# Decoder layer: latent attention, memory attention, gated convolution, feed-forward, final norm

A Trainium2 kernel in Tile, and a series of changes to it. Each change is traced through the code, then its result is given.

The kernel runs one layer on 256 tokens and 2048 features. `nc.sync` loads weights into three `raw` buffers. ScalarE and VectorE split each weight into float32r `hi` and `lo` halves, and TensorE multiplies these with split activations into eight PSUM banks (five `mmps`, three `atps`). Activations live in 2 KB tiles of the tag "slot", and the token factor `rs` of the first norm is applied after the projections. Attention heads are generators that `advance` interleaves with the `qx` projections and `gated_conv`. The down projection runs in two groups of 22 feature chunks, partly through `Two`, whose `fast` forms a 2×2 block product from seven products. Tile places every semaphore and hands a slot on when the last reader of its tile is done.

## The inputs

The reference program's inputs, by name, type and shape:

~~~text
x: float32 [1, 256, 2048]
mem: float32 [1, 256, 2048]
positions: int32 [1, 256]
mix_norm: float32 [1, 2048]
w_in: float32 [1, 2048, 11328]
q_norm: float32 [1, 512]
w_uq: float32 [1, 512, 1536]
kv_norm: float32 [1, 512]
w_ukv: float32 [1, 512, 2048]
w_o_mla: float32 [1, 1024, 2048]
conv_w: float32 [1, 3, 1024]
w_out_conv: float32 [1, 1024, 2048]
mem_norm: float32 [1, 2048]
w_mem_kv: float32 [1, 2048, 2048]
w_o_mem: float32 [1, 1024, 2048]
gate_bias: float32 [1, 6144]
w_o: float32 [1, 2048, 2048]
ffn_norm: float32 [1, 2048]
w_up: float32 [1, 2048, 11264]
ffn_conv_w: float32 [1, 3, 11264]
w_down: float32 [1, 5632, 2048]
final_norm: float32 [2048]
~~~

## The kernel

This version passes the check below.

~~~python
import math
from contextlib import ExitStack
import numpy as np
import concourse.bass as bass
import concourse.tile as tile
from concourse import mybir
from concourse._compat import with_exitstack
from concourse.masks import make_identity
F32 = mybir.dt.float32
F32R = mybir.dt.float32r
I32 = mybir.dt.int32
AF = mybir.ActivationFunctionType
ALU = mybir.AluOpType
AX = mybir.AxisListType
PSUM = bass.MemoryType.PSUM
P = 128
D = 2048
T = 256
KC = D // P
QL = 512
HEADS = 8
NOPE = 128
ROPE = 64
VD = 128
CW = 1024
XH = 4
XD = 256
FF = 5632
NFF = FF // P
NG = 2
GF = NFF // NG
EPS = 1e-6
WB = 2048
COLS = {}
_n = 0
for _name, _w in (
    ("mix", KC), ("mem", KC), ("qn", 4), ("kvn", 4), ("ffn", KC),
    ("cw", 3 * 8), ("invf", 1), ("sign", 1),
):
    COLS[_name] = _n
    _n += _w
NCOLS = _n
def _parts(c, bits, n):
    out = []
    for _ in range(n - 1):
        m, e = math.frexp(c)
        part = math.ldexp(round(math.ldexp(m, bits)), e - bits)
        out.append(part)
        c -= part
    out.append(c)
    return [float(np.float32(x)) for x in out]
TWO_PI = 2.0 * math.pi
WAKE = 6
NW = D // 512
KEPT = 10
FAST = (1, 3, 5, 7)
STEPS = "r - k0 v0 - q0 0 1 2 3 k1 v1 q1 4 5 - 6 - 7 -"
STEP = 4096.0
COARSE = _parts(TWO_PI * STEP, 7, 5)
FINE = _parts(TWO_PI, 11, 4)
MAGIC = 12582912.0
OUT_SHAPE = (2, P, D)
PI_IN = 3.1415925
@with_exitstack
def tile_kernel(ctx: ExitStack, tc: tile.TileContext, a, out):
    nc = tc.nc
    ctx.enter_context(nc.allow_low_precision(reason="float32r halves hold float32 exactly"))
    const = ctx.enter_context(tc.tile_pool(name="const", bufs=1))
    raws = ctx.enter_context(tc.tile_pool(name="raws", bufs=3))
    his = ctx.enter_context(tc.tile_pool(name="his", bufs=3))
    los = ctx.enter_context(tc.tile_pool(name="los", bufs=3))
    slots = ctx.enter_context(tc.tile_pool(name="slots", bufs=56))
    tmp = ctx.enter_context(tc.tile_pool(name="tmp", bufs=2))
    tiny = ctx.enter_context(tc.tile_pool(name="tiny", bufs=2))
    mmps = ctx.enter_context(tc.tile_pool(name="mmps", bufs=5, space=PSUM))
    atps = ctx.enter_context(tc.tile_pool(name="atps", bufs=3, space=PSUM))
    def f32(ap):
        return ap.bitcast(F32)
    def slot(name, dtype=F32):
        return slots.tile([P, 2 * T], dtype, tag="slot", name=name)
    def half(t, i):
        return t[:, i * T : (i + 1) * T]
    def temp(name):
        tag, bufs = {"hl": ("hl", 2), "t": ("t", 3), "s": ("s", 2)}.get(name, ("w", 4))
        w = 2 * T if tag == "w" else T
        return tmp.tile([P, w], F32, tag=tag, name=name, bufs=bufs)[:, 0:T]
    def wide(name):
        return tmp.tile([P, 2 * T], F32, tag="w", name=name, bufs=4)
    cols = const.tile([P, NCOLS], F32, name="cols")
    taps = const.tile([P, 6 * NFF], F32, name="taps")
    x0 = slot("xr")
    nc.scalar.dma_start(x0[:, 0:T], a["xT"][:, 0:T])
    nc.scalar.dma_start(cols, a["cols"])
    def col(name, i=0):
        if name == "fcw":
            return taps[:, i : i + 1]
        c = COLS[name] + i
        return cols[:, c : c + 1]
    ident = const.tile([P, P], F32, name="ident")
    make_identity(nc, ident)
    ones = const.tile([P, P], F32, name="ones")
    nc.gpsimd.memset(ones, 1.0)
    mhalf = const.tile([P, 2], F32, name="mhalf")
    nc.gpsimd.memset(mhalf, -0.5)
    begun = const.tile([P, 2], F32, name="begun")
    nc.scalar.activation(begun, mhalf, AF.Square)
    def load(src, n=WB, pieces=1):
        raw = raws.tile([P, WB], F32, tag="raw", name="raw")
        w = n // pieces
        for i in range(pieces):
            s = slice(i * w, (i + 1) * w)
            nc.sync.dma_start(raw[:, s], src[:, s])
            yield raw
    def split_pieces(raw, n=WB, pieces=4):
        hi = his.tile([P, WB], F32R, tag="hi", name="hi")
        lo = los.tile([P, WB], F32R, tag="lo", name="lo")
        w = n // pieces
        for i in range(pieces):
            s = slice(i * w, (i + 1) * w)
            nc.scalar.activation(hi[:, s], raw[:, s], AF.Copy)
            nc.vector.tensor_tensor(lo[:, s], raw[:, s], f32(hi[:, s]), op=ALU.subtract)
            yield hi, lo
    def halves(raw, n=WB, pieces=1):
        for hi, lo in split_pieces(raw, n, pieces):
            pass
        return hi, lo
    def block(src, n=WB, pieces=1):
        for raw in load(src, n, pieces):
            pass
        return halves(raw, n, pieces)
    def psum(pool=mmps, tag="mm"):
        return pool.tile([P, 2 * T], F32, tag=tag, name="ps")
    def mm(hi, lo, off, xs):
        ps = psum()
        acc(ps, hi, lo, off, xs, True, True)
        return ps
    def acc(ps, hi, lo, off, xs, first, final):
        n = len(xs)
        ks = [slice(off + k * P, off + (k + 1) * P) for k in range(n)]
        whole = n - 1 if final else n
        for k in range(whole):
            nc.tensor.matmul(ps, hi[:, ks[k]], xs[k], start=first and k == 0, stop=False)
        for k in range(n):
            nc.tensor.matmul(ps[:, 0:T], lo[:, ks[k]], xs[k][:, 0:T], start=False, stop=False)
        for k in range(whole, n):
            nc.tensor.matmul(ps, hi[:, ks[k]], xs[k], start=False, stop=True)
    def chunk(ps, hi, lo, o, x, first, final):
        w = slice(o, o + P)
        if first:
            nc.tensor.matmul(ps[:, 0:T], hi[:, w], x[:, 0:T], start=True, stop=False)
            nc.tensor.matmul(ps[:, T:], hi[:, w], x[:, T:], start=False, stop=False)
        elif not final:
            nc.tensor.matmul(ps, hi[:, w], x, start=False, stop=False)
    def low(ps, hi, lo, o, x, first, final):
        w = slice(o, o + P)
        nc.tensor.matmul(ps[:, 0:T], lo[:, w], x[:, 0:T], start=False, stop=False)
        if final:
            nc.tensor.matmul(ps, hi[:, w], x, start=False, stop=True)
    def total(ps):
        hl = temp("hl")
        nc.scalar.activation(hl, ps[:, T:], AF.Copy)
        t = temp("t")
        nc.vector.tensor_tensor(t, ps[:, 0:T], hl, op=ALU.add)
        return t
    def split(dst, src, gain=None):
        w = dst.shape[1] // 2
        if gain is None:
            nc.scalar.activation(dst[:, 0:w], src, AF.Copy)
            nc.vector.tensor_tensor(dst[:, w:], src, f32(dst[:, 0:w]), op=ALU.subtract)
        else:
            nc.scalar.activation(dst[:, 0:w], src, AF.Copy, scale=gain)
            nc.vector.scalar_tensor_tensor(
                dst[:, w:], src, gain, f32(dst[:, 0:w]), op0=ALU.mult, op1=ALU.subtract
            )
    def scaled(p1, by, name, gain=None):
        t = temp("t")
        nc.vector.tensor_tensor(t, p1, by, op=ALU.mult)
        d = slot(name, F32R)
        split(d, t, gain)
        return d
    def square_sum(sq, t, first):
        if first:
            nc.scalar.activation(sq, t, AF.Square)
        else:
            s = temp("s")
            nc.scalar.activation(s, t, AF.Square)
            nc.vector.tensor_tensor(sq, sq, s, op=ALU.add)
    def feature_sums(sq):
        ps = atps.tile([P, 2 * T], F32, tag="at", name="psm")
        for h in range(2):
            nc.tensor.matmul(
                ps[:, h : h + 1], sq[:, h * P : (h + 1) * P], ones[:, 0:1], start=True, stop=True
            )
        return ps[:, 0:2]
    def rsqrt(e, name):
        r = const.tile([P, 2], F32, name=name + "r")
        nc.gpsimd.tensor_tensor(r, e, mhalf, op=ALU.pow)
        return r
    def norm_factor(sq, n, name):
        e = tiny.tile([P, 2], F32, tag=name + "e", name=name + "e")
        nc.vector.tensor_scalar(e, feature_sums(sq), 1.0 / n, EPS, op0=ALU.mult, op1=ALU.add)
        return rsqrt(e, name)
    def spread(r, dst=None):
        ps = atps.tile([P, 2 * T], F32, tag="at", name="pss")
        for h in range(2):
            dg = tmp.tile([P, P], F32, tag="dg", name="dg")
            nc.vector.tensor_scalar(dg, ident, r[:, h : h + 1], None, op0=ALU.mult)
            nc.tensor.matmul(ps[:, h * P : (h + 1) * P], ones, dg, start=True, stop=True)
        if dst is None:
            return ps[:, 0:T]
        nc.scalar.activation(dst, ps[:, 0:T], AF.Copy)
        return dst
    class Tokens:
        def __init__(self, src, gain, name):
            self.src, self.gain, self.name = src, gain, name
            self.raw, self.xs = [], []
        def load(self, n):
            i = len(self.raw)
            t = self.raw[-1][0] if i % 2 else slot("xr")
            o = (i % 2) * T
            nc.sync.dma_start(t[:, o : o + n * T], self.src[:, i * T : (i + n) * T])
            self.raw += [(t, (i + j) % 2) for j in range(n)]
        def split(self, i):
            d = slot(f"{self.name}{i}", F32R)
            split(d, half(*self.raw[i]), col(self.gain, i))
            self.xs.append(d)
    def square(tok, k):
        square_sum(memsq, half(*tok.raw[k]), k == 0)
    win = iter(range(a["win"].shape[0]))
    def wblock(pieces=1):
        return block(a["win"][next(win)], pieces=pieces)
    wake = psum(atps, "at")
    for i in range(WAKE):
        nc.tensor.matmul(wake[:, 0:P], ones, ident, start=True, stop=True)
    tok = Tokens(a["xT"], "mix", "h")
    tok.raw.append((x0, 0))
    xs = tok.xs
    wl = [load(a["wkv"][b], pieces=4) for b in range(3)]
    for i in range(4):
        raw = next(wl[0])
        if i < 3:
            tok.load(1)
        wl[0] = wl[0] if i < 3 else raw
    for b in range(1, 3):
        for i in range(4):
            if i % 2 == 0:
                tok.load(2)
            raw = next(wl[b])
        wl[b] = raw
    for i in range(2):
        tok.load(2)
    nc.sync.dma_start(taps, a["taps"])
    first = [psum(atps, "at") for _ in range(2)] + [psum() for _ in range(2)]
    for b in range(4):
        raw = wl[b] if b < 3 else next(load(a["wkv"][b]))
        parts = split_pieces(raw)
        for k in range(4 * b, 4 * b + 4):
            tok.split(k)
            hi, lo = next(parts)
            for part in (chunk, low):
                for i in range(4):
                    part(first[i], hi, lo, (4 * (k % 4) + i) * P, xs[k], k == 0, k == KC - 1)
    def latent(p1, z, sq, gain, i):
        split(z, p1, col(gain, i))
        square_sum(sq, p1, i == 0)
    mem = Tokens(a["memT"], "mem", "m")
    ms = mem.xs
    zkv = [slot(f"zkv{i}", F32R) for i in range(4)]
    zq = [slot(f"zq{i}", F32R) for i in range(4)]
    kvsq, qsq, memsq = (half(slot("sq"), 0) for _ in range(3))
    for i in range(4):
        latent(total(first[i]), zkv[i], kvsq, "kvn", i)
    for i in range(4):
        latent(total(mm(*wblock(2 if i == 0 else 1), 0, xs)), zq[i], qsq, "qn", i)
        for _ in range(2):
            mem.load(2)
        for k in range(4 * i, 4 * i + 4):
            mem.split(k)
            square(mem, k)
    def token_factor():
        st = const.tile([P, 2], F32, name="xst")
        for h in range(2):
            for raw in load(a["xr"][h]):
                nc.scalar.activation(raw, raw, AF.Square, accum_out=st[:, h : h + 1])
            yield
        nc.vector.tensor_scalar(st, st, 1.0 / D, EPS, op0=ALU.mult, op1=ALU.add)
        rs = rsqrt(st, "x")
        rsb = spread(rs, const.tile([P, T], F32, name="rsb"))
        rs2 = const.tile([P, 2], F32, name="rs2")
        nc.vector.tensor_tensor(rs2, rs, rs, op=ALU.mult)
        rs2b = const.tile([P, T], F32, name="rs2b")
        nc.vector.tensor_tensor(rs2b, rsb, rsb, op=ALU.mult)
        yield rs, rsb, rs2, rs2b
    def latent_factor(sq, name, scale):
        e = tiny.tile([P, 2], F32, tag=name + "e", name=name + "e")
        nc.vector.scalar_tensor_tensor(
            e, feature_sums(sq), 1.0 / QL, rs2, op0=ALU.mult, op1=ALU.mult
        )
        nc.vector.tensor_scalar(e, e, EPS, None, op0=ALU.add)
        f = const.tile([P, 2], F32, name=name + "f")
        nc.vector.scalar_tensor_tensor(f, rsqrt(e, name), scale, rs, op0=ALU.mult, op1=ALU.mult)
        return f
    kx = []
    pend = []
    own = token_factor()
    mb = slot("mb")
    for i in range(8):
        pend.append(mm(*block(a["wmk"][i]), 0, ms))
        if i == 1:
            spread(norm_factor(memsq, D, "m"), half(mb, 0))
        if i >= 1:
            for ps in pend:
                kx.append(scaled(total(ps), half(mb, 0), f"kx{len(kx)}"))
            pend = []
        if i in (4, 6):
            next(own)
    rs, rsb, rs2, rs2b = next(own)
    def values(src, n, nblk, xs, name):
        ps = [psum() for _ in range(2)]
        for b in range(nblk):
            hi, lo = block(src[n * nblk + b])
            for k in range(4):
                x = xs[b * 4 + k]
                s = slice(k * 512, (k + 1) * 512)
                start, stop = b + k == 0, b == nblk - 1 and k == 3
                for h in range(2):
                    xh = x[:, h * P : (h + 1) * P]
                    xl = x[:, T + h * P : T + (h + 1) * P]
                    nc.tensor.matmul(ps[h], xh, hi[:, s], start=start, stop=False)
                    nc.tensor.matmul(ps[h], xh, lo[:, s], start=False, stop=False)
                    nc.tensor.matmul(ps[h], xl, hi[:, s], start=False, stop=stop)
        vs = []
        for h in range(2):
            vh, vl = slot(f"{name}h{n}{h}", F32R), slot(f"{name}l{n}{h}", F32R)
            nc.scalar.activation(vh, ps[h], AF.Copy)
            nc.vector.tensor_tensor(vl, ps[h], f32(vh), op=ALU.subtract)
            vs.append((vh, vl))
        return vs
    vx = []
    fb = const.tile([P, 2 * T], F32, name="fb")
    for n in range(2):
        vx.append(values(a["wmv"], n, 4, ms, "vx"))
        f = latent_factor(*((kvsq, "kv", 1.0), (qsq, "q", (NOPE + ROPE) ** -0.5))[n])
        spread(f, half(fb, n))
    pos = half(slot("pos", I32), 0)
    nc.scalar.dma_start(pos, a["pos"])
    ang = temp("ang")
    nc.vector.tensor_copy(ang, pos)
    nc.vector.tensor_scalar(ang, ang, col("invf"), None, op0=ALU.mult)
    for unit, parts in ((TWO_PI * STEP, COARSE), (TWO_PI, FINE)):
        n = temp("n")
        nc.vector.tensor_scalar(n, ang, 1.0 / unit, MAGIC, op0=ALU.mult, op1=ALU.add)
        nc.vector.tensor_scalar(n, n, MAGIC, None, op0=ALU.subtract)
        for c in parts:
            nc.vector.scalar_tensor_tensor(ang, n, -c, ang, op0=ALU.mult, op1=ALU.add)
    nc.vector.tensor_scalar(ang, ang, PI_IN, -PI_IN, op0=ALU.min, op1=ALU.max)
    rot = slot("rot")
    cos, sin = half(rot, 0), half(rot, 1)
    neg = temp("neg")
    nc.vector.tensor_scalar(neg, ang, -1.0, None, op0=ALU.mult)
    nc.vector.tensor_tensor(neg, neg, ang, op=ALU.max)
    nc.vector.tensor_scalar(neg, neg, -1.0, math.pi / 2, op0=ALU.mult, op1=ALU.add)
    nc.scalar.activation(sin, ang, AF.Sin)
    nc.scalar.activation(cos, neg, AF.Sin)
    nc.vector.tensor_scalar(sin, sin, col("sign"), None, op0=ALU.mult)
    def rope(x, w):
        sw = slot("sw")
        for q in range(4):
            o = q ^ 1
            nc.scalar.dma_start(
                sw[q * 32 : (q + 1) * 32, 0 : w * T], x[o * 32 : (o + 1) * 32, 0 : w * T]
            )
        for i in range(w):
            nc.vector.tensor_tensor(half(x, i), half(x, i), cos, op=ALU.mult)
            nc.vector.tensor_tensor(half(sw, i), half(sw, i), sin, op=ALU.mult)
            nc.vector.tensor_tensor(half(x, i), half(x, i), half(sw, i), op=ALU.add)
    def products(q, k):
        return [(q[:, 0:T], k[:, 0:T]), (q[:, T:], k[:, 0:T]), (q[:, 0:T], k[:, T:])]
    def attend(terms, row, vslices, name, res):
        ps = atps.tile([P, 2 * T], F32, tag="at", name="pss")
        for h in range(2):
            for i, (q, k) in enumerate(terms):
                nc.tensor.matmul(
                    half(ps, h), q[:, h * P : (h + 1) * P], k, start=i == 0, stop=i == len(terms) - 1
                )
        nm = tiny.tile([P, 2], F32, tag="nm", name="nm")
        nc.vector.tensor_reduce(
            nm, ps.rearrange("p (h k) -> p h k", h=2), axis=AX.X, op=ALU.max, negate=True
        )
        sm = tiny.tile([P, 2], F32, tag="sm", name="sm")
        p = slot("p")
        for h in range(2):
            nc.scalar.activation(
                half(p, h), half(ps, h), AF.Exp, bias=nm[:, h : h + 1], accum_out=sm[:, h : h + 1]
            )
        rc = tiny.tile([P, 2], F32, tag="rc", name="rc")
        nc.vector.reciprocal(rc, sm)
        for h in range(2):
            nc.vector.scalar_tensor_tensor(
                half(p, h), half(p, h), rc[:, h : h + 1], row, op0=ALU.mult, op1=ALU.mult
            )
        yield
        pst = atps.tile([P, 2 * T], F32, tag="at", name="pst")
        for c in range(2):
            for h in range(2):
                o = c * T + h * P
                nc.tensor.transpose(
                    pst[:, o : o + P], p[:, h * T + c * P : h * T + (c + 1) * P], ident
                )
        ph, pl = slot("ph", F32R), slot("pl", F32R)
        nc.scalar.activation(ph, pst, AF.Copy)
        nc.vector.tensor_tensor(pl, pst, f32(ph), op=ALU.subtract)
        yield
        for j, v in enumerate(vslices):
            po = atps.tile([P, 2 * T], F32, tag="at", name="po")
            for c, (vh, vl) in enumerate(v):
                nc.tensor.matmul(po[:, 0:T], vh, half(ph, c), start=c == 0, stop=False)
                nc.tensor.matmul(po[:, 0:T], vl, half(ph, c), start=False, stop=False)
                nc.tensor.matmul(po[:, 0:T], vh, half(pl, c), start=False, stop=c == 1)
            o = slot(f"{name}{j}", F32R)
            split(o, po[:, 0:T])
            res.append(o)
    oa, om = [], []
    kn, qn, qr, vn = {}, {}, {}, {}
    def latent_head(h):
        e = half(qr[h // 2], h % 2)
        c = slice((h % 4) * P, (h % 4 + 1) * P)
        return attend(
            products(qn[h], kn[h]) + [(e, krs[:, 0:T]), (e, krs[:, T:])], half(fb, 0),
            [[(vh[:, c], vl[:, c]) for vh, vl in vn[h // 4]]], f"oa{h}_", oa,
        )
    def memory_head(h):
        vsl = []
        for j in range(2):
            c = slice((h % 2) * T + j * P, (h % 2) * T + (j + 1) * P)
            vsl.append([(vh[:, c], vl[:, c]) for vh, vl in vx[h // 2]])
        return attend(
            products(qx[2 * h], kx[2 * h]) + products(qx[2 * h + 1], kx[2 * h + 1]), half(mb, 0),
            vsl, f"om{h}_", om,
        )
    flying = []
    def advance(start=None):
        for g in list(flying):
            if next(g, 0) == 0:
                flying.remove(g)
        if start is not None:
            next(start)
            flying.append(start)
    raw = next(load(a["wkr"], KC * ROPE))
    wk = his.tile([P, WB], F32R, tag="hi", name="wk")
    wk4 = wk.rearrange("p (k h c) -> p k h c", k=KC, h=2)
    raw3 = raw[:, 0 : KC * ROPE].rearrange("p (k c) -> p k c", k=KC)
    nc.scalar.activation(wk4[:, :, 0, :], raw3, AF.Copy)
    nc.vector.tensor_tensor(wk4[:, :, 1, :], raw3, f32(wk4[:, :, 0, :]), op=ALU.subtract)
    ps = psum()
    for k, x in enumerate(xs):
        nc.tensor.matmul(ps, wk[:, k * P : (k + 1) * P], x, start=k == 0, stop=k == KC - 1)
    both = total(ps)
    qx = []
    for i in range(8):
        qx.append(scaled(total(mm(*wblock(), 0, xs)), rsb, f"qx{i}", XD**-0.5))
        if i == 0:
            fold = tmp.tile([P, P], F32, tag="dg", name="fold")
            for h in range(2):
                nc.vector.tensor_tensor(
                    fold[:, 64 * h : 64 * h + 64], ident[:, 0:64], ident[:, 64:], op=ALU.add
                )
            ps = atps.tile([P, 2 * T], F32, tag="at", name="psk")
            nc.tensor.matmul(ps[:, 0:T], fold, both, start=True, stop=True)
            kr = slot("kr")
            nc.vector.tensor_tensor(half(kr, 0), ps[:, 0:T], rsb, op=ALU.mult)
            rope(kr, 1)
            krs = slot("krs", F32R)
            split(krs, half(kr, 0))
        advance(memory_head(i // 2) if i % 2 == 1 else None)
    def conv(x, dst, w, wi, wn):
        nc.scalar.activation(dst, x, AF.Copy, scale=col(w, wn + wi))
        nc.vector.scalar_tensor_tensor(
            dst[:, 1:T], x[:, 0 : T - 1], col(w, wi), dst[:, 1:T], op0=ALU.mult, op1=ALU.add
        )
        nc.vector.scalar_tensor_tensor(
            dst[:, 0 : T - 1], x[:, 1:T], col(w, 2 * wn + wi), dst[:, 0 : T - 1],
            op0=ALU.mult, op1=ALU.add,
        )
    yc = []
    def gated_conv():
        for i in range(8):
            v = temp("cv")
            ps = mm(*wblock(), 0, xs)
            nc.scalar.activation(v, ps[:, T:], AF.Copy)
            nc.vector.tensor_tensor(v, ps[:, 0:T], v, op=ALU.add)
            yield
            nc.vector.tensor_tensor(v, total(mm(*wblock(), 0, xs)), v, op=ALU.mult)
            nc.vector.tensor_tensor(v, v, rs2b, op=ALU.mult)
            u = temp("u")
            conv(v, u, "cw", i, 8)
            yield
            t = temp("t")
            nc.vector.tensor_tensor(t, total(mm(*wblock(), 0, xs)), rsb, op=ALU.mult)
            nc.vector.tensor_tensor(u, u, t, op=ALU.mult)
            y = slot(f"yc{i}", F32R)
            split(y, u)
            yc.append(y)
            yield
    def keys(b):
        hi, lo = block(a["wuk"][b])
        for i in range(4):
            kn[4 * b + i] = scaled(total(mm(hi, lo, i * 4 * P, zkv)), half(fb, 0), f"kn{4 * b + i}")
    def queries(b):
        hi, lo = block(a["wuq"][b])
        for i in range(4):
            qn[4 * b + i] = scaled(total(mm(hi, lo, i * 4 * P, zq)), half(fb, 1), f"qn{4 * b + i}")
    def rotary_queries():
        hi, lo = block(a["wuq"][2])
        for i in range(2):
            q = slot("qr")
            for j in range(2):
                p1 = total(mm(hi, lo, (2 * i + j) * 4 * P, zq))
                nc.vector.tensor_tensor(half(q, j), p1, half(fb, 1), op=ALU.mult)
            rope(q, 2)
            lows = slot("ql", F32R)
            for j in range(2):
                d = slot(f"qr{2 * i + j}", F32R)
                for e in range(2):
                    r, o = (slice(64 * n, 64 * n + 64) for n in (e, 1 - e))
                    x, low = half(q, j)[r], half(lows, j)[r]
                    nc.scalar.activation(half(d, e)[r], x, AF.Copy)
                    nc.vector.tensor_tensor(low, x, f32(half(d, e)[r]), op=ALU.subtract)
                    nc.gpsimd.dma_start(half(d, e)[o], low)
                qr[2 * i + j] = d
    gc = gated_conv()
    next(gc)
    advance()
    def latent_values(n):
        vn[n] = values(a["wuv"], n, 1, zkv, "vn")
    jobs = {"r": rotary_queries}
    for b in range(2):
        jobs.update({
            f"k{b}": lambda b=b: keys(b),
            f"v{b}": lambda b=b: latent_values(b),
            f"q{b}": lambda b=b: queries(b),
        })
    for step in STEPS.split():
        next(gc, None)
        if step in jobs:
            jobs[step]()
        advance(latent_head(int(step)) if step.isdigit() else None)
    for _ in gc:
        advance()
    while flying:
        advance()
    assert len(oa) == HEADS and len(om) == 2 * XH and len(yc) == 8
    def project(src, n, xs, hook=None):
        ps = [psum() for _ in range(2)]
        per = WB // 512
        for b in range(0, len(xs), per):
            cnt = min(per, len(xs) - b)
            hi, lo = block(src[n][:, b * 512 : (b + cnt) * 512], n=cnt * 512)
            for k in range(cnt):
                if hook is not None and b + k == len(xs) - 4:
                    hook()
                for h in range(2):
                    multiply(ps[h], xs[b + k], h, hi, lo, k, b + k == 0, b + k == len(xs) - 1)
        return ps
    def multiply(ps, x, h, hi, lo, k, first, final):
        xh, xl = x[:, h * P : (h + 1) * P], x[:, T + h * P : T + (h + 1) * P]
        s = slice(k * 512, (k + 1) * 512)
        nc.tensor.matmul(ps, xh, hi[:, s], start=first, stop=False)
        nc.tensor.matmul(ps, xh, lo[:, s], start=False, stop=False)
        nc.tensor.matmul(ps, xl, hi[:, s], start=False, stop=final)
    def turned(src, dst, gain=None):
        for c in range(0, 4, 2):
            pt = psum(atps, "at")
            for j in range(2):
                for h in range(2):
                    o = j * T + h * P
                    nc.tensor.transpose(
                        pt[:, o : o + P], src[h][:, (c + j) * P : (c + j + 1) * P], ident
                    )
            for j in range(2):
                split(dst[c + j], half(pt, j), None if gain is None else col("ffn", gain + c + j))
    def token_sums(t):
        a11, a21, a12, a22 = (t[:, i * P : (i + 1) * P] for i in range(4))
        w = wide("sums")
        s1, s2, s3, s4 = (w[:, i * P : (i + 1) * P] for i in range(4))
        nc.vector.tensor_tensor(s1, a21, a22, op=ALU.subtract)
        nc.vector.tensor_tensor(s3, a21, a11, op=ALU.subtract)
        nc.vector.tensor_tensor(s2, a11, s1, op=ALU.subtract)
        nc.vector.tensor_tensor(s4, a12, s2, op=ALU.subtract)
        sh, sl = slot("sh", F32R), slot("sl", F32R)
        nc.scalar.activation(sh, w, AF.Copy)
        nc.vector.tensor_tensor(sl, w, f32(sh), op=ALU.subtract)
        return sh, sl
    class Two:
        def __init__(self, src, xs, sums):
            self.src, self.xs, self.sums = src, xs, sums
            self.pairs = len(xs) // 2
            n, s = self.pairs - len(sums), len(sums)
            self.left = {"q1": 3 * s, "q5": 3 * s, "q6": 3 * s, "q7": 3 * s,
                         "q2": 3 * s + 6 * n, "q3": 3 * s + 6 * n, "q4": 3 * s + 6 * n, "d": 6 * n}
            self.begun = set()
            self.q = {name: psum() for name in ("q1", "q6", "q7", "q5", "q2")}
            self.q.update({name: psum(atps, "at") for name in ("q3", "q4", "d")})
        def add(self, name, xh, xl, hi, lo, piece):
            s = slice(piece * 512, (piece + 1) * 512)
            for x, w in ((xh, hi), (xh, lo), (xl, hi)):
                self.left[name] -= 1
                nc.tensor.matmul(
                    self.q[name], x, w[:, s], start=name not in self.begun,
                    stop=self.left[name] == 0,
                )
                self.begun.add(name)
        def part(self, x, h):
            return x[:, h * P : (h + 1) * P], x[:, T + h * P : T + (h + 1) * P]
        def plain(self, p):
            hi, lo = block(self.src[:, p * WB : (p + 1) * WB])
            for j, x in enumerate(self.xs[2 * p : 2 * p + 2]):
                for h in range(2):
                    for g in range(2):
                        piece = ((0, 1), (3, 2))[j][g]
                        self.add((("q2", "q3"), ("q4", "d"))[h][g], *self.part(x, h), hi, lo, piece)
        def fast(self, p):
            raw = next(load(self.src[:, p * WB : (p + 1) * WB]))
            b = [raw[:, i * 512 : (i + 1) * 512] for i in range(4)]
            def two(*parts):
                hi = his.tile([P, WB], F32R, tag="hi", name="hi")
                lo = los.tile([P, WB], F32R, tag="lo", name="lo")
                for s in parts:
                    nc.scalar.activation(hi[:, s], raw[:, s], AF.Copy)
                    nc.vector.tensor_tensor(lo[:, s], raw[:, s], f32(hi[:, s]), op=ALU.subtract)
                return hi, lo
            hi, lo = two(slice(0, 512), slice(1024, 2048))
            nc.vector.tensor_tensor(raw[:, 0:1024], raw[:, 0:1024], raw[:, 512:1536], op=ALU.add)
            nc.vector.tensor_tensor(b[2], b[0], b[2], op=ALU.add)
            nc.vector.tensor_tensor(b[3], b[2], b[3], op=ALU.add)
            hi2, lo2 = two(slice(0, 1024), slice(1024, 2048))
            x1, x2_ = self.xs[2 * p : 2 * p + 2]
            sh, sl = self.sums[p]
            def sums(i):
                return sh[:, (i - 1) * P : i * P], sl[:, (i - 1) * P : i * P]
            self.add("q1", *self.part(x1, 0), hi, lo, 0)
            self.add("q3", *sums(4), hi, lo, 2)
            self.add("q2", *self.part(x2_, 0), hi, lo, 3)
            self.add("q5", *sums(1), hi2, lo2, 0)
            self.add("q7", *sums(3), hi2, lo2, 1)
            self.add("q6", *sums(2), hi2, lo2, 2)
            self.add("q4", *self.part(x2_, 1), hi2, lo2, 3)
        def run(self):
            for p in range(self.pairs):
                (self.fast if p in self.sums else self.plain)(p)
            return self.q
    def added(q, c):
        def plus(x, y, op=ALU.add):
            nc.vector.tensor_tensor(x, x, y, op=op)
        c1, u = wide("c1"), wide("u")
        nc.scalar.activation(c1, q["q1"], AF.Copy)
        plus(c[0][0], c1)
        nc.vector.tensor_tensor(u, q["q6"], c1, op=ALU.subtract)
        plus(c[1][0], u, ALU.subtract)
        plus(c[1][0], q["q7"], ALU.subtract)
        plus(u, q["q5"])
        plus(c[0][1], u)
        plus(c[1][1], u)
        plus(c[1][1], q["q7"])
        plus(c[0][0], q["q2"])
        plus(c[0][1], q["q3"])
        plus(c[1][0], q["q4"])
        plus(c[1][1], q["d"])
    mg = [slot(f"mg{i}", F32R) for i in range(KC)]
    pending = []
    def flush():
        while pending:
            pending.pop(0)()
    for n in range(NW):
        ms_ = [slot(f"m{h}") for h in range(2)]
        for br, (w, src) in enumerate((("woa", oa), ("woc", yc), ("wom", om))):
            bias = wide("bias")
            nc.scalar.dma_start(bias, a["gb"][:, br * D + n * 512 : br * D + (n + 1) * 512])
            gp = project(a["wg"], br * NW + n, xs, flush)
            gs = []
            for h in range(2):
                g = ms_[h] if br == 0 else wide("g")
                nc.vector.scalar_tensor_tensor(
                    g, gp[h], rs[:, h : h + 1], bias, op0=ALU.mult, op1=ALU.add
                )
                nc.scalar.activation(g, g, AF.Sigmoid)
                gs.append(g)
            bp = project(a[w], n, src)
            for h in range(2):
                nc.vector.tensor_tensor(gs[h], bp[h], gs[h], op=ALU.mult)
                if br:
                    nc.vector.tensor_tensor(ms_[h], ms_[h], gs[h], op=ALU.add)
        pending.append(lambda ms_=ms_, n=n: turned(ms_, mg[4 * n : 4 * n + 4]))
    x2 = [[slot(f"x2{h}") for n in range(NW)] for h in range(2)]
    h2 = [slot(f"h2_{i}", F32R) for i in range(KC)]
    fst = const.tile([P, 2 * NW], F32, name="fst")
    def squares(st, x, h, n):
        junk = wide("junk")
        nc.scalar.activation(junk, x, AF.Square, accum_out=st[:, h * NW + n : h * NW + n + 1])
    def mean_square(st, name, cnt=NW):
        e = tiny.tile([P, 2], F32, tag=name + "e", name=name + "e")
        nc.vector.tensor_reduce(
            e, st.rearrange("p (h n) -> p h n", h=2)[:, :, 0:cnt], axis=AX.X, op=ALU.add
        )
        nc.vector.tensor_scalar(e, e, 1.0 / D, EPS, op0=ALU.mult, op1=ALU.add)
        return e
    for n in range(NW):
        for h in range(2):
            nc.sync.dma_start(x2[h][n], a["xr"][h][:, n * 512 : (n + 1) * 512])
        ps = project(a["wo"], n, mg, flush)
        for h in range(2):
            x = x2[h][n]
            nc.vector.tensor_tensor(x, ps[h], x, op=ALU.add)
            squares(fst, x, h, n)
        pending.append(
            lambda n=n: turned([x2[h][n] for h in range(2)], h2[4 * n : 4 * n + 4], 4 * n)
        )
    rfb, pair, sums = [], [], {}
    def up(c):
        ps = []
        for part in range(2):
            hi, lo = block(a["wup"][2 * c + part])
            ps.append(psum())
            if pending:
                for k in range(KC - 4):
                    s_ = slice(k * P, (k + 1) * P)
                    nc.tensor.matmul(ps[-1], hi[:, s_], h2[k], start=k == 0, stop=False)
                flush()
                for k in range(KC):
                    s_ = slice(k * P, (k + 1) * P)
                    nc.tensor.matmul(ps[-1][:, 0:T], lo[:, s_], h2[k][:, 0:T], start=False, stop=False)
                for k in range(KC - 4, KC):
                    s_ = slice(k * P, (k + 1) * P)
                    nc.tensor.matmul(ps[-1], hi[:, s_], h2[k], start=False, stop=k == KC - 1)
            else:
                acc(ps[-1], hi, lo, 0, h2, True, True)
        if not rfb:
            rfb.append(spread(rsqrt(mean_square(fst, "f"), "f"), half(fb, 0)))
        us, vs = wide("u"), wide("v")
        for part in range(2):
            t = total(ps[part])
            u, v = half(us, part), half(vs, part)
            nc.vector.tensor_tensor(u, t, rfb[0], op=ALU.mult)
            conv(u, v, "fcw", part * NFF + c, 2 * NFF)
        s = half(us, 0)
        p, j = c % GF // 2, c % 2
        if p in FAST:
            if j == 0:
                pair.append(slot("pair"))
            s = half(pair[-1], j)
        nc.scalar.activation(s, half(vs, 0), AF.Silu)
        nc.vector.tensor_tensor(s, s, half(vs, 1), op=ALU.mult)
        f = slot(f"f{c}", F32R)
        split(f, s)
        if p in FAST and j == 1:
            sums[p] = token_sums(pair.pop())
        return f
    ost = const.tile([P, 2 * NW], F32, name="ost")
    gains = [slot("gains") for n in range(NW)]
    for g in range(NG):
        fs = [up(c) for c in range(g * GF, (g + 1) * GF)]
        last = g == NG - 1
        if last:
            for n in range(NW):
                nc.scalar.dma_start(gains[n], a["fing"][:, n * 512 : (n + 1) * 512])
        for n in range(0, 2 if last else NW, 2):
            q = Two(a["wd2"][g * NW // 2 + n // 2], fs, sums).run()
            added(q, [[x2[h][n + i] for i in range(2)] for h in range(2)])
            if last:
                for h in range(2):
                    for i in range(2):
                        x = x2[h][n + i]
                        squares(ost, x, h, n + i)
                        nc.vector.tensor_tensor(x, x, gains[n + i], op=ALU.mult)
        for n in range(2, NW - 1 if last else 2):
            ps = project(a["wdn"], n - 2, fs)
            for h in range(2):
                x = x2[h][n]
                nc.vector.tensor_tensor(x, ps[h], x, op=ALU.add)
                if last:
                    squares(ost, x, h, n)
                    nc.vector.tensor_tensor(x, x, gains[n], op=ALU.mult)
    n = NW - 1
    rest = mean_square(ost, "o", NW - 1)
    po = [psum() for _ in range(2)]
    def finish(h):
        y = x2[h][n]
        nc.vector.tensor_tensor(y, po[h], y, op=ALU.add)
        squares(ost, y, h, n)
        m = tiny.tile([P, 1], F32, tag="om", name="om")
        nc.vector.tensor_scalar(
            m, ost[:, h * NW + n : h * NW + n + 1], 1.0 / D, rest[:, h : h + 1],
            op0=ALU.mult, op1=ALU.add,
        )
        r = tiny.tile([P, 1], F32, tag="or", name="or")
        nc.gpsimd.tensor_tensor(r, m, mhalf[:, 0:1], op=ALU.pow)
        nc.vector.tensor_tensor(y, y, gains[n], op=ALU.mult)
        res = raws.tile([P, WB], F32, tag="raw", name="res")
        for i in (0, n, 1, 2):
            s = slice(i * 512, (i + 1) * 512)
            if i in (0, 1):
                nc.scalar.activation(res[:, s], x2[h][i], AF.Copy, scale=r)
            else:
                nc.vector.tensor_scalar(res[:, s], x2[h][i], r, None, op0=ALU.mult)
            (nc.sync if i in (n, 2) else nc.scalar).dma_start(out[h][:, s], res[:, s])
    late = []
    src = a["wdn"][n - 2]
    for b in range(0, GF, 4):
        cnt = min(4, GF - b)
        raw = raws.tile([P, WB], F32, tag="raw", name="raw")
        nc.sync.dma_start(raw[:, 0 : cnt * 512], src[:, b * 512 : (b + cnt) * 512])
        if b + cnt <= GF - KEPT:
            hi, lo = halves(raw)
            for k in range(cnt):
                for h in range(2):
                    multiply(po[h], fs[b + k], h, hi, lo, k, b + k == 0, False)
            continue
        for k in range(cnt):
            hi, lo = slot("wh", F32R), slot("wl", F32R)
            piece = raw[:, k * 512 : (k + 1) * 512]
            nc.scalar.activation(hi, piece, AF.Copy)
            nc.vector.tensor_tensor(lo, piece, f32(hi), op=ALU.subtract)
            late.append((b + k, hi, lo))
    for h in range(2):
        for k, hi, lo in late:
            multiply(po[h], fs[k], h, hi, lo, 0, False, k == GF - 1)
        finish(h)
def _rows(w):
    k, n = w.shape
    return w.reshape(k // P, P, n // P, P).transpose(2, 1, 0, 3)
def _blocks(w, per):
    t = _rows(w)
    n, p, kc, c = t.shape
    return t.reshape(n // per, per, p, kc, c).transpose(0, 2, 1, 3, 4).reshape(n // per, p, -1)
def _wide(w, per):
    k, n = w.shape
    t = w.reshape(k // (P * per), per, P, n // 512, 512).transpose(3, 0, 2, 1, 4)
    return t.reshape(-1, P, per * 512)
def _groups(w, parts=1):
    k, n = w.shape
    t = w.reshape(parts, k // (P * parts), P, n // 512, 512).transpose(0, 3, 2, 1, 4)
    return t.reshape(parts * (n // 512), P, -1)
def _quads(w, parts=1):
    k, n = w.shape
    t = w.reshape(parts, k // (2 * P * parts), 2, P, n // 1024, 2, 512)
    t = t.transpose(0, 4, 3, 1, 2, 5, 6).reshape(parts, n // 1024, P, -1, 4, 512)
    t = t[:, :, :, :, [0, 1, 3, 2]]
    return t.reshape(parts * (n // 1024), P, -1)
def _colmajor(v):
    return np.asarray(v).reshape(-1, P).T
def _layout(x, mem, positions, mix_norm, w_in, q_norm, w_uq, kv_norm, w_ukv, w_o_mla, conv_w,
            w_out_conv, mem_norm, w_mem_kv, w_o_mem, gate_bias, w_o, ffn_norm, w_up, ffn_conv_w,
            w_down, final_norm):
    def feature_major(t):
        return t[0].T.reshape(KC, P, T).transpose(1, 0, 2).reshape(P, KC * T)
    o_kr = 2 * QL
    o_c = o_kr + ROPE
    o_qx = o_c + 3 * CW
    o_g = o_qx + XH * XD
    r = np.arange
    order = [r(QL), r(o_qx, o_g)]
    for i in range(8):
        order += [o_c + part * CW + i * P + r(P) for part in (0, 2, 1)]
    h = r(HEADS)[:, None]
    nope = (h * (NOPE + ROPE) + r(NOPE)).ravel()
    rot = (h * (NOPE + ROPE) + NOPE + r(ROPE)).ravel()
    keys = (h * (NOPE + VD) + r(NOPE)).ravel()
    vals = (h * (NOPE + VD) + NOPE + r(VD)).ravel()
    inv_freq = (10000.0 ** (-r(0, ROPE, 2) / ROPE)).astype(np.float32)
    sign = np.where(r(P) % 64 < 32, -1.0, 1.0).astype(np.float32)
    cols = [
        _colmajor(mix_norm[0]), _colmajor(mem_norm[0]), _colmajor(q_norm[0]),
        _colmajor(kv_norm[0]), _colmajor(ffn_norm[0]), _colmajor(conv_w[0]),
        inv_freq[r(P) % 32][:, None], sign[:, None],
    ]
    up = _blocks(w_up[0], 1).reshape(2, NFF, P, WB).transpose(1, 0, 2, 3).reshape(2 * NFF, P, WB)
    return {
        "xT": feature_major(x),
        "memT": feature_major(mem),
        "pos": np.broadcast_to(positions[0], (P, T)),
        "cols": np.concatenate(cols, axis=1),
        "taps": _colmajor(ffn_conv_w[0]),
        "wkv": _wide(w_in[0][:, QL : 2 * QL], 4),
        "wkr": w_in[0][:, o_kr:o_c].reshape(KC, P, ROPE).transpose(1, 0, 2).reshape(P, KC * ROPE),
        "win": _blocks(w_in[0][:, np.concatenate(order)], 1),
        "wmk": _blocks(w_mem_kv[0][:, : XH * XD], 1),
        "wmv": _wide(w_mem_kv[0][:, XH * XD :], 4),
        "wuk": _blocks(w_ukv[0][:, keys], 4),
        "wuv": _wide(w_ukv[0][:, vals], 4),
        "wuq": _blocks(w_uq[0][:, np.concatenate([nope, rot])], 4),
        "wg": _groups(w_in[0][:, o_g:]),
        "gb": np.broadcast_to(gate_bias[0], (P, 3 * D)),
        "woa": _groups(w_o_mla[0]),
        "woc": _groups(w_out_conv[0]),
        "wom": _groups(w_o_mem[0]),
        "wo": _groups(w_o[0]),
        "xr": x[0].reshape(2, P, D),
        "wup": up,
        "wd2": _quads(w_down[0], NG)[0:3],
        "wdn": _groups(w_down[0], NG)[6:8],
        "fing": np.broadcast_to(final_norm, (P, D)),
    }
def kernel(**inputs):
    import concourse.bacc as _bacc
    from concourse.bass_utils import run_bass_kernel_spmd as _run
    laid = _layout(**{k: np.asarray(v) for k, v in inputs.items()})
    nc = _bacc.Bacc("TRN2", target_bir_lowering=False, num_devices=1)
    arrays, aps = {}, {}
    for name, v in laid.items():
        v = np.ascontiguousarray(v)
        arrays[f"in_{name}"] = v
        aps[name] = nc.dram_tensor(
            f"in_{name}", v.shape, mybir.dt.from_np(v.dtype), kind="ExternalInput"
        ).ap()
    out = nc.dram_tensor("out_0", OUT_SHAPE, F32, kind="ExternalOutput").ap()
    with tile.TileContext(nc, schedule_with_timeline_sim=True) as tc:
        tile_kernel(tc, aps, out)
    res = _run(nc, [arrays], core_ids=[0]).results[0]["out_0"]
    return np.asarray(res).reshape(1, T, D)
~~~

## The check

Each version is built for the chip and then run in the instruction-level simulator with its race detector on. The run must end, and the outputs must be finite and agree with the reference within bounds. A version can fail by a data race (a PSUM bank conflict among them), a semaphore race, a deadlock, NaN or inf, wrong values, a read of memory that it has not written, or a refusal by the build. The simulator fills memory that was never written with NaN and refuses most reads of bytes that still belong to an earlier tile. Tile gives a tile its slot at its first write; tiles of one tag take their slots in the order in which the code first writes them, while other ready work may be reordered; a deadlock over slots is found when the kernel is built.

## Change 1, to the kernel above

~~~diff
--- before.py
+++ after.py
@@ -53,7 +53,6 @@
 WAKE = 6
 NW = D // 512
 KEPT = 10
-FAST = (1, 3, 5, 7)
 STEPS = "r - k0 v0 - q0 0 1 2 3 k1 v1 q1 4 5 - 6 - 7 -"
 STEP = 4096.0
 COARSE = _parts(TWO_PI * STEP, 7, 5)
@@ -68,8 +67,8 @@
     const = ctx.enter_context(tc.tile_pool(name="const", bufs=1))
     raws = ctx.enter_context(tc.tile_pool(name="raws", bufs=3))
     his = ctx.enter_context(tc.tile_pool(name="his", bufs=3))
-    los = ctx.enter_context(tc.tile_pool(name="los", bufs=3))
-    slots = ctx.enter_context(tc.tile_pool(name="slots", bufs=56))
+    los = ctx.enter_context(tc.tile_pool(name="los", bufs=2))
+    slots = ctx.enter_context(tc.tile_pool(name="slots", bufs=54))
     tmp = ctx.enter_context(tc.tile_pool(name="tmp", bufs=2))
     tiny = ctx.enter_context(tc.tile_pool(name="tiny", bufs=2))
     mmps = ctx.enter_context(tc.tile_pool(name="mmps", bufs=5, space=PSUM))
@@ -81,14 +80,14 @@
     def half(t, i):
         return t[:, i * T : (i + 1) * T]
     def temp(name):
-        tag, bufs = {"hl": ("hl", 2), "t": ("t", 3), "s": ("s", 2)}.get(name, ("w", 4))
+        tag, bufs = {"hl": ("hl", 2), "t": ("t", 3), "s": ("s", 2), "sq": ("sq", 3)}.get(name, ("w", 4))
         w = 2 * T if tag == "w" else T
         return tmp.tile([P, w], F32, tag=tag, name=name, bufs=bufs)[:, 0:T]
     def wide(name):
         return tmp.tile([P, 2 * T], F32, tag="w", name=name, bufs=4)
     cols = const.tile([P, NCOLS], F32, name="cols")
     taps = const.tile([P, 6 * NFF], F32, name="taps")
-    x0 = slot("xr")
+    x0 = slots.tile([P, 2 * T], F32, tag="raw", name="xr", bufs=4)
     nc.scalar.dma_start(x0[:, 0:T], a["xT"][:, 0:T])
     nc.scalar.dma_start(cols, a["cols"])
     def col(name, i=0):
@@ -216,7 +215,7 @@
             self.raw, self.xs = [], []
         def load(self, n):
             i = len(self.raw)
-            t = self.raw[-1][0] if i % 2 else slot("xr")
+            t = self.raw[-1][0] if i % 2 else slots.tile([P, 2 * T], F32, tag="raw", name="xr", bufs=4)
             o = (i % 2) * T
             nc.sync.dma_start(t[:, o : o + n * T], self.src[:, i * T : (i + n) * T])
             self.raw += [(t, (i + j) % 2) for j in range(n)]
@@ -267,7 +266,7 @@
     ms = mem.xs
     zkv = [slot(f"zkv{i}", F32R) for i in range(4)]
     zq = [slot(f"zq{i}", F32R) for i in range(4)]
-    kvsq, qsq, memsq = (half(slot("sq"), 0) for _ in range(3))
+    kvsq, qsq, memsq = temp("sq"), temp("sq"), temp("sq")
     for i in range(4):
         latent(total(first[i]), zkv[i], kvsq, "kvn", i)
     for i in range(4):
@@ -715,7 +714,7 @@
         pending.append(
             lambda n=n: turned([x2[h][n] for h in range(2)], h2[4 * n : 4 * n + 4], 4 * n)
         )
-    rfb, pair, sums = [], [], {}
+    rfb = []
     def up(c):
         ps = []
         for part in range(2):
@@ -743,17 +742,10 @@
             nc.vector.tensor_tensor(u, t, rfb[0], op=ALU.mult)
             conv(u, v, "fcw", part * NFF + c, 2 * NFF)
         s = half(us, 0)
-        p, j = c % GF // 2, c % 2
-        if p in FAST:
-            if j == 0:
-                pair.append(slot("pair"))
-            s = half(pair[-1], j)
         nc.scalar.activation(s, half(vs, 0), AF.Silu)
         nc.vector.tensor_tensor(s, s, half(vs, 1), op=ALU.mult)
         f = slot(f"f{c}", F32R)
         split(f, s)
-        if p in FAST and j == 1:
-            sums[p] = token_sums(pair.pop())
         return f
     ost = const.tile([P, 2 * NW], F32, name="ost")
     gains = [slot("gains") for n in range(NW)]
@@ -763,17 +755,8 @@
         if last:
             for n in range(NW):
                 nc.scalar.dma_start(gains[n], a["fing"][:, n * 512 : (n + 1) * 512])
-        for n in range(0, 2 if last else NW, 2):
-            q = Two(a["wd2"][g * NW // 2 + n // 2], fs, sums).run()
-            added(q, [[x2[h][n + i] for i in range(2)] for h in range(2)])
-            if last:
-                for h in range(2):
-                    for i in range(2):
-                        x = x2[h][n + i]
-                        squares(ost, x, h, n + i)
-                        nc.vector.tensor_tensor(x, x, gains[n + i], op=ALU.mult)
-        for n in range(2, NW - 1 if last else 2):
-            ps = project(a["wdn"], n - 2, fs)
+        for n in range(NW - last):
+            ps = project(a["wdn"], g * NW + n, fs)
             for h in range(2):
                 x = x2[h][n]
                 nc.vector.tensor_tensor(x, ps[h], x, op=ALU.add)
@@ -804,7 +787,7 @@
                 nc.vector.tensor_scalar(res[:, s], x2[h][i], r, None, op0=ALU.mult)
             (nc.sync if i in (n, 2) else nc.scalar).dma_start(out[h][:, s], res[:, s])
     late = []
-    src = a["wdn"][n - 2]
+    src = a["wdn"][(NG - 1) * NW + n]
     for b in range(0, GF, 4):
         cnt = min(4, GF - b)
         raw = raws.tile([P, WB], F32, tag="raw", name="raw")
@@ -840,12 +823,6 @@
     k, n = w.shape
     t = w.reshape(parts, k // (P * parts), P, n // 512, 512).transpose(0, 3, 2, 1, 4)
     return t.reshape(parts * (n // 512), P, -1)
-def _quads(w, parts=1):
-    k, n = w.shape
-    t = w.reshape(parts, k // (2 * P * parts), 2, P, n // 1024, 2, 512)
-    t = t.transpose(0, 4, 3, 1, 2, 5, 6).reshape(parts, n // 1024, P, -1, 4, 512)
-    t = t[:, :, :, :, [0, 1, 3, 2]]
-    return t.reshape(parts * (n // 1024), P, -1)
 def _colmajor(v):
     return np.asarray(v).reshape(-1, P).T
 def _layout(x, mem, positions, mix_norm, w_in, q_norm, w_uq, kv_norm, w_ukv, w_o_mla, conv_w,
@@ -896,8 +873,7 @@
         "wo": _groups(w_o[0]),
         "xr": x[0].reshape(2, P, D),
         "wup": up,
-        "wd2": _quads(w_down[0], NG)[0:3],
-        "wdn": _groups(w_down[0], NG)[6:8],
+        "wdn": _groups(w_down[0], NG),
         "fing": np.broadcast_to(final_norm, (P, D)),
     }
 def kernel(**inputs):
~~~

The change computes with project every part of the down projection that Two computed, drops the use of Two, token_sums and _quads, cuts los to 2 and slots to 54, and gives the xr and square-sum tiles their own tags. Two things are to be checked: whether 54 slots and four "raw" buffers cover every tile live together, and whether each wdn index selects the _groups block for its g and n.

The tag "slot" is fullest in the merge at `n` = 3: `xs` 16, `oa` 8, `yc` 8, `om` 8, `mg` 12 and the two new `ms_` tiles, 54. When `values` writes its first four `vx` tiles, `xs` 16, `zkv` and `zq` 8, `ms` 16, `kx` 8 and `mb` 1 make 53 with them. Under "raw", a load waits for the splits (for `mem` also the squares) of the tile four before it, and of loaded data those need only `x0` and `cols` from `nc.scalar` and what is queued ahead of it on `nc.sync`. Staging 64 KB, `slots` 116, `tmp` 19 and `const` about 7 come to 206 of the roughly 208 KB usable. The tiles are covered.

`_groups(w_down[0], NG)` reshapes to (2, 22, 128, 4, 512) and puts part and column block first, so a block's index is part × 4 + column. `project(a["wdn"], g * NW + n, fs)` takes 0 to 3 for `g` = 0 and 4 to 6 under `range(NW - last)`. `src` takes 1 × 4 + 3 = 7. Each block meets the 22 chunks of its own group, once.

Verdict: it passes the check.

Result: the version passed the check.

## Change 2, on top of change 1

~~~diff
--- before.py
+++ after.py
@@ -215,7 +215,7 @@
             self.raw, self.xs = [], []
         def load(self, n):
             i = len(self.raw)
-            t = self.raw[-1][0] if i % 2 else slots.tile([P, 2 * T], F32, tag="raw", name="xr", bufs=4)
+            t = self.raw[-1][0] if i % 2 else slot("xr")
             o = (i % 2) * T
             nc.sync.dma_start(t[:, o : o + n * T], self.src[:, i * T : (i + n) * T])
             self.raw += [(t, (i + j) % 2) for j in range(n)]
@@ -266,7 +266,7 @@
     ms = mem.xs
     zkv = [slot(f"zkv{i}", F32R) for i in range(4)]
     zq = [slot(f"zq{i}", F32R) for i in range(4)]
-    kvsq, qsq, memsq = temp("sq"), temp("sq"), temp("sq")
+    kvsq, qsq, memsq = (half(slot("sq"), 0) for _ in range(3))
     for i in range(4):
         latent(total(first[i]), zkv[i], kvsq, "kvn", i)
     for i in range(4):
@@ -578,93 +578,6 @@
                     )
             for j in range(2):
                 split(dst[c + j], half(pt, j), None if gain is None else col("ffn", gain + c + j))
-    def token_sums(t):
-        a11, a21, a12, a22 = (t[:, i * P : (i + 1) * P] for i in range(4))
-        w = wide("sums")
-        s1, s2, s3, s4 = (w[:, i * P : (i + 1) * P] for i in range(4))
-        nc.vector.tensor_tensor(s1, a21, a22, op=ALU.subtract)
-        nc.vector.tensor_tensor(s3, a21, a11, op=ALU.subtract)
-        nc.vector.tensor_tensor(s2, a11, s1, op=ALU.subtract)
-        nc.vector.tensor_tensor(s4, a12, s2, op=ALU.subtract)
-        sh, sl = slot("sh", F32R), slot("sl", F32R)
-        nc.scalar.activation(sh, w, AF.Copy)
-        nc.vector.tensor_tensor(sl, w, f32(sh), op=ALU.subtract)
-        return sh, sl
-    class Two:
-        def __init__(self, src, xs, sums):
-            self.src, self.xs, self.sums = src, xs, sums
-            self.pairs = len(xs) // 2
-            n, s = self.pairs - len(sums), len(sums)
-            self.left = {"q1": 3 * s, "q5": 3 * s, "q6": 3 * s, "q7": 3 * s,
-                         "q2": 3 * s + 6 * n, "q3": 3 * s + 6 * n, "q4": 3 * s + 6 * n, "d": 6 * n}
-            self.begun = set()
-            self.q = {name: psum() for name in ("q1", "q6", "q7", "q5", "q2")}
-            self.q.update({name: psum(atps, "at") for name in ("q3", "q4", "d")})
-        def add(self, name, xh, xl, hi, lo, piece):
-            s = slice(piece * 512, (piece + 1) * 512)
-            for x, w in ((xh, hi), (xh, lo), (xl, hi)):
-                self.left[name] -= 1
-                nc.tensor.matmul(
-                    self.q[name], x, w[:, s], start=name not in self.begun,
-                    stop=self.left[name] == 0,
-                )
-                self.begun.add(name)
-        def part(self, x, h):
-            return x[:, h * P : (h + 1) * P], x[:, T + h * P : T + (h + 1) * P]
-        def plain(self, p):
-            hi, lo = block(self.src[:, p * WB : (p + 1) * WB])
-            for j, x in enumerate(self.xs[2 * p : 2 * p + 2]):
-                for h in range(2):
-                    for g in range(2):
-                        piece = ((0, 1), (3, 2))[j][g]
-                        self.add((("q2", "q3"), ("q4", "d"))[h][g], *self.part(x, h), hi, lo, piece)
-        def fast(self, p):
-            raw = next(load(self.src[:, p * WB : (p + 1) * WB]))
-            b = [raw[:, i * 512 : (i + 1) * 512] for i in range(4)]
-            def two(*parts):
-                hi = his.tile([P, WB], F32R, tag="hi", name="hi")
-                lo = los.tile([P, WB], F32R, tag="lo", name="lo")
-                for s in parts:
-                    nc.scalar.activation(hi[:, s], raw[:, s], AF.Copy)
-                    nc.vector.tensor_tensor(lo[:, s], raw[:, s], f32(hi[:, s]), op=ALU.subtract)
-                return hi, lo
-            hi, lo = two(slice(0, 512), slice(1024, 2048))
-            nc.vector.tensor_tensor(raw[:, 0:1024], raw[:, 0:1024], raw[:, 512:1536], op=ALU.add)
-            nc.vector.tensor_tensor(b[2], b[0], b[2], op=ALU.add)
-            nc.vector.tensor_tensor(b[3], b[2], b[3], op=ALU.add)
-            hi2, lo2 = two(slice(0, 1024), slice(1024, 2048))
-            x1, x2_ = self.xs[2 * p : 2 * p + 2]
-            sh, sl = self.sums[p]
-            def sums(i):
-                return sh[:, (i - 1) * P : i * P], sl[:, (i - 1) * P : i * P]
-            self.add("q1", *self.part(x1, 0), hi, lo, 0)
-            self.add("q3", *sums(4), hi, lo, 2)
-            self.add("q2", *self.part(x2_, 0), hi, lo, 3)
-            self.add("q5", *sums(1), hi2, lo2, 0)
-            self.add("q7", *sums(3), hi2, lo2, 1)
-            self.add("q6", *sums(2), hi2, lo2, 2)
-            self.add("q4", *self.part(x2_, 1), hi2, lo2, 3)
-        def run(self):
-            for p in range(self.pairs):
-                (self.fast if p in self.sums else self.plain)(p)
-            return self.q
-    def added(q, c):
-        def plus(x, y, op=ALU.add):
-            nc.vector.tensor_tensor(x, x, y, op=op)
-        c1, u = wide("c1"), wide("u")
-        nc.scalar.activation(c1, q["q1"], AF.Copy)
-        plus(c[0][0], c1)
-        nc.vector.tensor_tensor(u, q["q6"], c1, op=ALU.subtract)
-        plus(c[1][0], u, ALU.subtract)
-        plus(c[1][0], q["q7"], ALU.subtract)
-        plus(u, q["q5"])
-        plus(c[0][1], u)
-        plus(c[1][1], u)
-        plus(c[1][1], q["q7"])
-        plus(c[0][0], q["q2"])
-        plus(c[0][1], q["q3"])
-        plus(c[1][0], q["q4"])
-        plus(c[1][1], q["d"])
     mg = [slot(f"mg{i}", F32R) for i in range(KC)]
     pending = []
     def flush():
~~~

The change moves the later xr tiles and kvsq, qsq and memsq back to the "slot" tag, and deletes token_sums, Two and added. Two things are to be checked: whether the 54 slots let values write all its vx tiles while kvsq and qsq hold slots until latent_factor reads them, and whether nothing that still runs refers to a deleted definition.

When `values` for `n` = 0 comes to its four writes, "slot" holds `xs` 16, `zkv` and `zq` 8, `ms` 16, `kx` 8, `mb` 1, `kvsq` and `qsq`: 51. Three `vx` tiles bring 54, and the last `vl` must wait. Its wait ends without itself. The only remaining reader of `kvsq` is `feature_sums`, two matmuls into an `atps` tile; they need no new "slot" tile and no `vx`, so they can go ahead on TensorE and give the slot up. The `vx` tiles of `n` = 1 follow matmuls that end the use of `ms`. The merge at `n` = 3 needs 16 + 24 + 12 + 2 = 54, with the square sums long gone. The later xr tiles meet at most 16 `xs`, 8 latents, 16 `ms` and 3 sums. The slots suffice.

In the version it starts from, `up` ends with `split(f, s)` and `return f`, and the down projection calls `project` in every trip. `finish` and the last loop use `multiply`, `halves` and `squares`. No remaining line names `token_sums`, `Two` or `added`, so the deletion removes no executed code.

Verdict: it passes the check.

Result: the version passed the check.

## Change 3, on top of change 2

~~~diff
--- before.py
+++ after.py
@@ -215,7 +215,7 @@
             self.raw, self.xs = [], []
         def load(self, n):
             i = len(self.raw)
-            t = self.raw[-1][0] if i % 2 else slot("xr")
+            t = self.raw[-1][0] if i % 2 else slots.tile([P, 2 * T], F32, tag="raw", name="xr", bufs=4)
             o = (i % 2) * T
             nc.sync.dma_start(t[:, o : o + n * T], self.src[:, i * T : (i + n) * T])
             self.raw += [(t, (i + j) % 2) for j in range(n)]
@@ -266,7 +266,7 @@
     ms = mem.xs
     zkv = [slot(f"zkv{i}", F32R) for i in range(4)]
     zq = [slot(f"zq{i}", F32R) for i in range(4)]
-    kvsq, qsq, memsq = (half(slot("sq"), 0) for _ in range(3))
+    kvsq, qsq, memsq = temp("sq"), temp("sq"), temp("sq")
     for i in range(4):
         latent(total(first[i]), zkv[i], kvsq, "kvn", i)
     for i in range(4):
~~~

The change puts the xr tiles of Tokens.load under the four-buffer "raw" tag and takes kvsq, qsq and memsq from the three-buffer "sq" tag of tmp. Two things are to be checked: whether each "raw" buffer can be released by its splits without waiting on a load queued behind it on nc.sync, and whether the three "sq" tiles keep their contents until feature_sums reads them.

On `nc.sync` the code queues weight pieces and token loads alternately. With `x0` first, the fifth "raw" tile is loaded at the start of `b` = 2. It takes the buffer of `x0`, which `tok.split(0)` and `tok.split(1)` free. Those need `x0`, `cols` and two "slot" tiles, and the ScalarE work between them needs the first piece of `wl[0]`, queued earlier. The next three loads wait for splits 2 to 7, whose data and pieces of `wl[0]` and `wl[1]` are also ahead. In the `mem` loop, two tiles are loaded and then split and squared in the same trip, so the tile four before is always read by code ahead of the load. No wait closes on itself.

`temp("sq")` is called three times, and the tag "sq" has three buffers of 1 KB, so no tile takes over another's. `kvsq`, `qsq` and `memsq` stay until their matmuls in `feature_sums`. The memory holds too: 64 KB staging, 116 in `slots`, 19 in `tmp` and about 7 in `const` stay below 208.

Verdict: it passes the check.

Result: the version passed the check.

## Change 4, to the kernel above

~~~diff
--- before.py
+++ after.py
@@ -468,7 +468,7 @@
             ps = atps.tile([P, 2 * T], F32, tag="at", name="psk")
             nc.tensor.matmul(ps[:, 0:T], fold, both, start=True, stop=True)
             kr = slot("kr")
-            nc.vector.tensor_tensor(half(kr, 0), ps[:, 0:T], rsb, op=ALU.mult)
+            nc.scalar.activation(half(kr, 0), ps[:, 0:T], AF.Copy)
             rope(kr, 1)
             krs = slot("krs", F32R)
             split(krs, half(kr, 0))
@@ -491,7 +491,6 @@
             nc.vector.tensor_tensor(v, ps[:, 0:T], v, op=ALU.add)
             yield
             nc.vector.tensor_tensor(v, total(mm(*wblock(), 0, xs)), v, op=ALU.mult)
-            nc.vector.tensor_tensor(v, v, rs2b, op=ALU.mult)
             u = temp("u")
             conv(v, u, "cw", i, 8)
             yield
~~~

The change copies the folded rotary key into kr without multiplying by rsb, and drops the multiplication of v by rs2b in gated_conv. Two things are to be checked: whether kr carries the token factor rs that the scores in latent_head need by the time krs is split, and whether v carries the factor of both its projections before conv mixes neighbouring tokens.

`Tokens.split` scales the input by `col(self.gain, i)` only, so each projection of `xs` lacks the token factor `rs`. `both` is such a projection, and `fold` only adds its two parts. After the plain copy, `rope` multiplies by `cos` and `sin`, and `split(krs, half(kr, 0))` has no gain. In `latent_head` the terms from `kn` carry `half(fb, 0)`, built with `rs`, while the `krs` terms carry no factor of the key's token. `row` multiplies after `AF.Exp` and cannot mend a score. The rotary part of each score is off by 1/`rs`.

`v` is the product of two projections, so it lacks `rs` squared. `conv` then adds tokens t−1, t and t+1, each with its own missing factor. The later `rsb` product in `t` serves the third projection alone, and nothing reads `rs2b` any more. `rs` comes from each token's mean square, so the error varies by token and no later line undoes it. The slot counts are unchanged: the damage is wrong numbers in `oa` and `yc`, and through them in `out`.

Verdict: it gives wrong values.

Result: the version gave wrong values.

~~~text
output 0 (1, 256, 2048): relative error 3.663e-02 (under 2e-2 is asked for); farthest at (0, 202, 1850): 35.62799835205078 for 50.77790451049805
~~~

## Change 5, to the kernel above

~~~diff
--- before.py
+++ after.py
@@ -68,8 +68,8 @@
     const = ctx.enter_context(tc.tile_pool(name="const", bufs=1))
     raws = ctx.enter_context(tc.tile_pool(name="raws", bufs=3))
     his = ctx.enter_context(tc.tile_pool(name="his", bufs=3))
-    los = ctx.enter_context(tc.tile_pool(name="los", bufs=3))
-    slots = ctx.enter_context(tc.tile_pool(name="slots", bufs=56))
+    los = ctx.enter_context(tc.tile_pool(name="los", bufs=2))
+    slots = ctx.enter_context(tc.tile_pool(name="slots", bufs=54))
     tmp = ctx.enter_context(tc.tile_pool(name="tmp", bufs=2))
     tiny = ctx.enter_context(tc.tile_pool(name="tiny", bufs=2))
     mmps = ctx.enter_context(tc.tile_pool(name="mmps", bufs=5, space=PSUM))
@@ -81,7 +81,7 @@
     def half(t, i):
         return t[:, i * T : (i + 1) * T]
     def temp(name):
-        tag, bufs = {"hl": ("hl", 2), "t": ("t", 3), "s": ("s", 2)}.get(name, ("w", 4))
+        tag, bufs = {"hl": ("hl", 2), "t": ("t", 3), "s": ("s", 2), "sq": ("sq", 3)}.get(name, ("w", 4))
         w = 2 * T if tag == "w" else T
         return tmp.tile([P, w], F32, tag=tag, name=name, bufs=bufs)[:, 0:T]
     def wide(name):
~~~

The change cuts los from 3 to 2 buffers and slots from 56 to 54, and adds an "sq" entry to temp that no call uses. Two things are to be checked: whether 54 slots cover every stretch, from values writing vx beside kvsq and qsq to up holding h2, x2, f and sums, and whether two los buffers suffice where fast keeps lo and lo2 together.

At the first `vx` writes, `xs` 16, `zkv` and `zq` 8, `ms` 16, `kx` 8, `mb` 1, `kvsq` and `qsq` make 51. The fourth write would make 55, so it waits for one slot. `feature_sums(kvsq)` frees it: its matmuls write an `atps` tile and need neither a new "slot" tile nor `vx`, so they may go first. The merge at `n` = 3 holds `xs` 16, `oa`, `yc` and `om` 24, `mg` 12 and `ms_` 2: 54. After the first 22 calls of `up`, `h2` 16, `x2` 8, `f` 22 and four pairs of `sh` and `sl` make 54, each `pair` tile having been read and freed by `token_sums`. The attention steps stay below that, and the `late` tiles make at most 54 with `x2` 8, `f` 22, `gains` 4 and 20 of their own. All stretches are covered.

`fast` writes `lo` and then `lo2`, two "lo" tiles for two buffers. The buffer for `lo2` was last used by the preceding pair, whose matmuls stand earlier. The next pair's "lo" waits for the "q1", "q3" and "q2" matmuls, which need nothing from that pair. Every other caller works one `block` at a time, so both cuts hold.

Verdict: it passes the check.

Result: the version passed the check.
